# A change to a kernel

A Trainium2 kernel in raw Bass. Each change is traced through the code before it is run; then its result is given, and at the end why.

## The inputs

From the reference program:

~~~python
D_MODEL = 1024
BATCH = 1
SEQ = 1024
DEPTH = 2
GRID_W = 64
CTX_LEN = 256
N_EVEN = (DEPTH + 1) // 2
N_ODD = DEPTH // 2
MOD_CHUNKS = 6
EPS = 1e-6
CHUNK = 128
GMLP_GROUP_W = 128
D_GMLP = D_MODEL // 2
GMLP_GROUPS = D_GMLP // GMLP_GROUP_W
FOURIER_GROUP_W = 128
D_FOURIER = D_MODEL // 2
FOURIER_GROUPS = D_FOURIER // FOURIER_GROUP_W
EVEN_IN = 2 * D_GMLP + D_FOURIER
EVEN_MIX = D_GMLP + D_FOURIER
HEAD_DIM = 64
N_HEADS = (D_MODEL // 2) // HEAD_DIM
N_KV_HEADS = 2
Q_PER_KV = N_HEADS // N_KV_HEADS
WINDOW = 128
ATT_BLOCK = 128
AXIS_DIM = HEAD_DIM // 2
ROPE_BASE = 10000.0
D_CONV = D_MODEL // 2
CONV_WIDTH = 3
Q_W = N_HEADS * HEAD_DIM
KV_W = N_KV_HEADS * HEAD_DIM
ODD_SPLITS = (Q_W, Q_W + KV_W, Q_W + 2 * KV_W, Q_W + 2 * KV_W + D_CONV, Q_W + 2 * KV_W + 2 * D_CONV)
ODD_IN = Q_W + 2 * KV_W + 3 * D_CONV
ODD_MIX = Q_W + D_CONV
N_EXPERTS = 64
TOP_K = 6
D_EXPERT = 256
D_SHARED = 256
ROUTED_SCALE = 2.5
EXPERT_BLOCK = 128
_drawn_inputs = setup_inputs
def setup_inputs(seed: int = 0) -> dict:
    key = jax.random.key(seed)
    k = jax.random.split(key, 26)
    d = D_MODEL
    def nrm(kk, shape, scale):
        return jax.random.normal(kk, shape, jnp.float32) * scale
    return {
        "x": nrm(k[0], (BATCH, SEQ, d), 1.0),
        "c": nrm(k[1], (BATCH, d), 1.0),
        "ctx": nrm(k[2], (BATCH, CTX_LEN, d), 1.0),
        "c_ctx": nrm(k[3], (d,), 1.0),
        "ada_w": nrm(k[4], (DEPTH, d, MOD_CHUNKS * d), 0.01),
        "ada_b": nrm(k[5], (DEPTH, MOD_CHUNKS * d), 0.02),
        "norm1_g": 1.0 + nrm(k[6], (DEPTH, d), 0.02),
        "norm2_g": 1.0 + nrm(k[7], (DEPTH, d), 0.02),
        "ev_w_in": nrm(k[8], (N_EVEN, d, EVEN_IN), d ** -0.5),
        "ev_w_s": nrm(k[9], (N_EVEN, GMLP_GROUPS, CHUNK, CHUNK), CHUNK ** -0.5),
        "ev_b_s": 1.0 + nrm(k[10], (N_EVEN, GMLP_GROUPS, CHUNK), 0.02),
        "ev_w_out": nrm(k[11], (N_EVEN, EVEN_MIX, d), EVEN_MIX ** -0.5),
        "od_w_in": nrm(k[12], (N_ODD, d, ODD_IN), d ** -0.5),
        "od_q_norm_g": 1.0 + nrm(k[13], (N_ODD, HEAD_DIM), 0.02),
        "od_k_norm_g": 1.0 + nrm(k[14], (N_ODD, HEAD_DIM), 0.02),
        "od_sink": nrm(k[15], (N_ODD, N_HEADS), 0.5),
        "od_conv_w": nrm(k[16], (N_ODD, CONV_WIDTH, D_CONV), CONV_WIDTH ** -0.5),
        "od_w_out": nrm(k[17], (N_ODD, ODD_MIX, d), ODD_MIX ** -0.5),
        "router_w": nrm(k[18], (DEPTH, d, N_EXPERTS), d ** -0.5),
        "router_b": nrm(k[19], (DEPTH, N_EXPERTS), 0.01),
        "exp_w_gate": nrm(k[20], (DEPTH, N_EXPERTS, d, D_EXPERT), d ** -0.5),
        "exp_w_up": nrm(k[21], (DEPTH, N_EXPERTS, d, D_EXPERT), d ** -0.5),
        "exp_w_down": nrm(k[22], (DEPTH, N_EXPERTS, D_EXPERT, d), D_EXPERT ** -0.5),
        "sh_w_gate": nrm(k[23], (DEPTH, d, D_SHARED), d ** -0.5),
        "sh_w_up": nrm(k[24], (DEPTH, d, D_SHARED), d ** -0.5),
        "sh_w_down": nrm(k[25], (DEPTH, D_SHARED, d), D_SHARED ** -0.5),
    }
def setup_inputs(seed=0):
    import zlib
    import numpy as np
    out = dict(_drawn_inputs(seed))
    spreads = {}
    factors = {'ctx': 4.28,
     'c_ctx': 2.861,
     'norm1_g': 3.633,
     'ev_b_s': 5.468,
     'od_q_norm_g': 49.982,
     'od_k_norm_g': 48.606,
     'od_sink': 8.0,
     'norm2_g': 3.302}
    for name, (base, spread) in spreads.items():
        noise = np.random.default_rng([zlib.crc32(name.encode()), seed]).standard_normal(out[name].shape)
        drawn = base * np.exp(spread * noise) if base else spread * noise
        out[name] = __import__('jax').numpy.asarray(drawn.astype(out[name].dtype))
    for name, factor in factors.items():
        out[name] = (out[name] * factor).astype(out[name].dtype)
    return out
~~~

## The kernel

This version passes the check below. Parts that the changes do not touch are left out, as marked.

~~~python
from contextlib import ExitStack
import numpy as np
import concourse.bass as bass
from concourse import mybir
F32, BF16, I32, U32 = mybir.dt.float32, mybir.dt.bfloat16, mybir.dt.int32, mybir.dt.uint32
ALU = mybir.AluOpType
ACT = mybir.ActivationFunctionType
AX = mybir.AxisListType
ds = bass.ds
P = 128
D = 1024
KT = D // P
SEQ, CTX = 1024, 256
LT, CT = SEQ // P, CTX // P
NT = LT + CT
TOK = SEQ + CTX
# ... lines 17 to 19 left out
HEADS, KVH, DH = 8, 2, 64
QW, KVW = HEADS * DH, KVH * DH
ODD_IN = QW + 2 * KVW + 3 * HALF
ROPE = DH // 4
NE, TOPK, DE = 64, 6, 256
SCALE_ROUTED = 2.5
# ... lines 26 to 32 left out
UNIT = P // 2
HALF_Y = TOK
NBLK = blocks_bound(TOK)
TABLE = NBLK + 4
# ... lines 37 to 44 left out
class Machine:
    def __init__(self, nc, ctx, io):
        self.nc, self.ctx, self.io, self.sems = nc, ctx, io, {}
        def sb(name, shape, dt=F32):
            return ctx.enter_context(nc.sbuf_tensor(name, shape, dt))
        self.ht = sb("ht", [P, KT * TOK])
        self.arena = sb("arena", [P, W_COLS + KT * TOK])
        self.w = self.arena[:, 0:W_COLS]
        self.mx = self.arena[:, W_COLS:W_COLS + KT * TOK]
        self.bc = sb("bc", [P, 4 * D])
        self.gt = sb("gt", [P, 2 * D])
        self.st = sb("st", [P, 2 * D])
        self.kv = sb("kv", [P, NT * 2 * KVW])
        self.ident = sb("ident", [P, P])
        self.ones = sb("ones", [P, P], BF16)
        self.before = sb("before", [P, P], BF16)
        self.iota_e = sb("iota_e", [P, NE])
        self.iota_unit = sb("iota_unit", [P, 2])
        self.iota_rank = sb("iota_rank", [P, 2])
        self.band = sb("band", [P, 3 * P])
# ... lines 65 to 71 stand in the diff
        self.regs = self.kv[0:1, 1024:1024 + 4 * P + 2].bitcast(I32)
        self.ps = ctx.enter_context(nc.psum_tensor("ps", [P, 8 * BANK], F32))
# ... lines 74 to 77 left out
        self.h2 = dram("h2", [TOK, D])
# ... lines 79 to 82 left out
    def sem(self, name):
        if name not in self.sems:
            self.sems[name] = self.ctx.enter_context(self.nc.semaphore(name))
# ... lines 86 to 94 left out
def settle(eng, sem):
    eng.sem_inc(sem)
def bcast(row, parts=P):
# ... lines 98 to 103 stand in the diff
        self.mine = []
    def signals(self, stage, names):
        return [self.own(f"{stage}_{name}") for name in names.split()]
# ... lines 107 to 115 left out
    def dve(self, dve):
        pass
    def pe(self, pe):
        pass
class Setup(Stage):
    def __init__(self, m):
        super().__init__(m)
        self.made, self.loaded = self.signals("setup", "made loaded")
    def sync(self, sp):
        m, io = self.m, self.m.io
# ... lines 126 to 153 left out
class Modulation(Stage):
# ... lines 155 to 157 left out
    COLS = MOD // GROUPS
    def __init__(self, m, layer):
        super().__init__(m)
        self.product, self.rows, self.ready, self.stored = self.signals("mod", "product rows ready stored")
        self.layer = layer
        self.slab = [self.own(f"weights_part{i}") for i in range(self.RING)]
# ... lines 164 to 167 left out
        m, io, L = self.m, self.m.io, self.layer
# ... lines 169 to 186 left out
        m, te = self.m, self.nc.tensor
# ... lines 188 to 195 left out
    def dve(self, dve):
        m, v = self.m, self.nc.vector
        row = m.ht[:, 0:self.COLS]
        dve.wait_ge(self.rows, 16 * 2 * self.GROUPS)
        dve.wait_ge(self.product, KT)
        v.tensor_tensor(row, m.ps[:, 0:self.COLS], m.mx[:, 0:self.COLS], ALU.add)
        dve.drain()
        for g in range(self.GROUPS):
            c = slice(2 * BANK, 3 * BANK) if g % 2 == 0 else slice(0, BANK)
            part = row[32 * g:32 * g + 32, c]
            last = v.scalar_tensor_tensor(part, part, 1.0, m.mx[32 * g:32 * g + 32, self.COLS:self.COLS + BANK],
                                          ALU.add, ALU.mult)
        last.then_inc(self.ready, 1)
class NormIn(Stage):
    def __init__(self, m, layer):
        super().__init__(m)
        self.mods, self.x_new, self.squared, self.varied, self.rooted = self.signals("norm", "mods x_new squared varied rooted")
        self.hready, self.transposed, self.hta, self.htd = self.signals("norm", "hready transposed hta htd")
        self.rows, self.rows_out = self.signals("in", "rows rows_out")
        self.layer = layer
        self.xl = [self.own(f"in_x{i}") for i in range(2)]
        self.xs = [self.own(f"in_xs{i}") for i in range(2)]
        self.wl = self.own(f"in_w")
        if layer == 0:
            self.win, self.cols, self.tiles = EVEN_IN, [(HALF, HALF)], range(NT)
        else:
            self.win, self.cols, self.tiles = ODD_IN, [(0, QW), (QW, 2 * KVW)], range(NT)
# ... lines 223 to 237 left out
        m, io, L = self.m, self.m.io, self.layer
        win = io["ev_w_in" if L == 0 else "od_w_in"][0].rearrange("(p k) n -> p k n", k=KT)
        for i, (row, seg) in enumerate(((0, 1), (0, 0), (1, 1), (1, 0))):
# ... lines 241 to 339 left out
        m, te = self.m, self.nc.tensor
# ... lines 341 to 364 left out
        last = te.transpose(m.ps[:, bank * BANK + k * P:bank * BANK + (k + 1) * P], by_slab[:, k, :], m.ident[:, :])
# ... lines 366 to 368 left out
    def __init__(self, m):
        super().__init__(m)
        self.ws, self.wst, self.wst_sb, self.gelu_v, self.stats = self.signals("mix", "ws wst wst_sb gelu_v stats")
        self.std, self.vn, self.product, self.done, self.spatial = self.signals("mix", "std vn product done spatial")
        self.gated, self.bias, self.zero, self.zeroed = self.signals("mix", "gated bias zero zeroed")
    def sync(self, sp):
        m, io = self.m, self.m.io
# ... lines 376 to 394 left out
        m, te = self.m, self.nc.tensor
# ... lines 396 to 420 left out
        for q, (_, slab, c0, n) in enumerate(self.chunks()):
# ... lines 422 to 454 left out
        bias = m.st[:, 0:512].rearrange("p (g n) -> p g n", g=4)
# ... lines 456 to 464 left out
    def __init__(self, m, out):
        super().__init__(m)
        self.out = out
        self.channel_in = self.own("mix_channel_in")
        self.tables, self.channel, self.spread_a, self.spread_d, self.cosine = self.signals("mix", "tables channel spread_a spread_d cosine")
        self.sine, self.sin_sb, self.folded, self.ctx_sum, self.ctx_out = self.signals("mix", "sine sin_sb folded ctx_sum ctx_out")
    def sync(self, sp):
        m, io = self.m, self.m.io
# ... lines 473 to 481 left out
        m, te = self.m, self.nc.tensor
# ... lines 483 to 512 left out
        small = m.w[:, 8704:8704 + CT * 512].rearrange("p (t s n) -> p t s n", t=CT, s=2)
# ... lines 514 to 534 left out
    def dve(self, dve):
        m, v, H = self.m, self.nc.vector, self.H
        for t in range(NT):
            dve.wait_ge(self.channel, t + 1)
            v.tensor_copy(self.spectrum(t)[:, 512:1024], m.bank(2 * (t % 2) + 1)).then_inc(self.spread_d, 1)
        for g in range(4):
            out = m.mx[:, (4 + g) * TOK:(4 + g) * TOK + SEQ]
            cosines, sines = m.bank(3 * (g % 2)), m.st[:, (g % 2) * 512:(g % 2 + 1) * 512]
            dve.wait_ge(self.cosine, g + 1)
            dve.wait_ge(self.sin_sb, g + 1)
            v.tensor_tensor(out[:, 0:H], cosines, sines, ALU.subtract)
            v.tensor_copy(out[:, H:H + 1], m.bank(3 * (g % 2) + 2, 1))
            v.tensor_tensor(out[:, SEQ - 1:H:-1], cosines[:, 1:H], sines[:, 1:H], ALU.add).then_inc(self.folded, 1)
# ... lines 548 to 553 left out
    def __init__(self, m, own, layer):
        self.m, self.nc, self.layer = m, m.nc, layer
        self.product, self.rows, self.passed, self.evacuated = (own(f"side_{x}") for x in ("product", "rows", "passed", "evacuated"))
        self.ready, self.stored = own("side_ready"), own("side_stored")
        self.chunk = [own(f"side_chunk{i}") for i in range(self.RING)]
# ... lines 559 to 566 left out
        m, io, L, g = self.m, self.m.io, self.layer, self.nc.gpsimd
        bias = io["ada_b"][L].rearrange("(q g n) -> g q n", q=3, g=4)
# ... lines 569 to 589 left out
        m, te = self.m, self.nc.tensor
# ... lines 591 to 609 left out
        last = v.scalar_tensor_tensor(part[half, :], part[half, :], 1.0, self.gain()[half, :], ALU.add, ALU.mult)
        if q == 2:
            last.then_inc(self.ready, 1)
class MixOut(Stage):
    def __init__(self, m, layer, tiles):
        super().__init__(m)
        self.mods, self.x_new, self.squared, self.varied, self.rooted = self.signals("norm", "mods x_new squared varied rooted")
        self.hready, self.transposed, self.hta, self.htd = self.signals("norm", "hready transposed hta htd")
        self.wl, self.product, self.gated_y, self.logit, self.logit_out = self.signals("out", "wl product gated_y logit logit_out")
        self.layer, self.tiles = layer, tiles
        self.wout_at, self.hrow_at = self.W_OUT[layer], self.W_HROW[layer]
        self.router_at, self.junk_at = self.wout_at + KT * D, self.hrow_at + 2 * D
        self.xl = [self.own(f"out_x{i}") for i in range(2)]
# ... lines 623 to 625 left out
        self.shared_w = m.sem("route_shared_w")
    def logit_bank(self, t):
        c = 6 * BANK + (t % 2) * NE
        return self.m.ps[:, c:c + NE]
# ... lines 630 to 641 left out
    def load_weights(self, sp):
        m, io, L = self.m, self.m.io, self.layer
# ... lines 644 to 654 left out
    def prefetch_shared(self, sp):
        m, io, L = self.m, self.m.io, self.layer
        for part in expert_parts(m, SHARED_AT[L], io["sh_w_gate"][L], io["sh_w_up"][L], io["sh_w_down"][L]):
            sp.dma_start(*part).then_inc(self.shared_w, 16)
    def sync(self, sp):
        m, io, L = self.m, self.m.io, self.layer
        for i, (row, seg) in enumerate(((0, 4), (0, 3), (1, 4), (1, 3))):
            sp.dma_start(m.bc[:, i * D:(i + 1) * D],
                         bcast(m.modrow[L, row, seg * D:(seg + 1) * D])).then_inc(self.mods, 16)
# ... lines 664 to 669 stand in the diff
                tok = slice(t * P, (t + 1) * P)
# ... lines 671 to 692 left out
    def act(self, act):
        m, a = self.m, self.nc.scalar
        n = self.tiles
        for t in range(n + 2):
# ... lines 697 to 703 left out
            if 1 <= t <= n:
                u = t - 1
                act.wait_ge(self.transposed, u + 1)
                a.copy(self.ht_part(u, 0), m.bank(4).rearrange("p (k n) -> p k n", k=4)).then_inc(self.hta, 1)
# ... lines 708 to 722 stand in the diff
                        self.side.take(dve, q)
            if t < n:
                c = 0 if t < LT else 1
                dve.wait_ge(self.product, t + 1)
# ... lines 727 to 742 left out
                v.tensor_tensor(self.hrow(t), self.hrow(t), m.bc[:, (2 * c + 1) * D:(2 * c + 2) * D],
                                ALU.add).then_inc(self.hready, 1)
            if t >= 1:
# ... lines 746 to 751 stand in the diff
        pe.wait_ge(self.wl, 64 if self.layer else 32)
# ... lines 753 to 783 left out
class OddProjections(Stage):
# ... lines 785 to 790 left out
    def __init__(self, m):
        super().__init__(m)
        self.tables, self.means, self.std, self.product, self.gin_out = self.signals("mix", "tables means std product gin_out")
        self.z_out, self.out_done = self.signals("mix", "z_out out_done")
    def sync(self, sp):
        m, io = self.m, self.m.io
# ... lines 797 to 813 left out
        m, te = self.m, self.nc.tensor
# ... lines 815 to 926 left out
class Attention(Stage):
    UNITS = LT * HEADS // KVH
# ... lines 929 to 943 left out
        self.pt_d, self.product, self.r_made, self.r_sb, self.o_out = self.signals("mix", "pt_d product r_made r_sb o_out")
# ... lines 945 to 978 left out
    def small(self, i, n):
        o = self.SMALL_AT + (i % 4) * 10 + 2 * n
        return self.m.ht[:, o:o + 2]
# ... lines 982 to 984 left out
        m, io = self.m, self.m.io
# ... lines 986 to 998 left out
        m, te = self.m, self.nc.tensor
# ... lines 1000 to 1004 left out
        def score(i):
            t, j = divmod(i, 4)
            n, first = self.band_width(t), self.key_tiles(t)[0]
            lhs = [self.qt(t)[h * DH:(h + 1) * DH, j, :] for h in range(KVH)]
            for h in range(KVH):
                te.matmul(m.bank(h, n), lhs[h], self.kt(h, first, n), start=True, stop=True)
            for h in range(KVH):
                last = te.matmul(m.bank(2 + h, CTX), lhs[h], self.kt(h, LT, CTX), start=True, stop=True)
            last.then_inc(self.scored, 1)
# ... lines 1014 to 1125 left out
    def dve(self, dve):
# ... lines 1127 to 1132 left out
        mask = m.band[:, :]
# ... lines 1134 to 1139 left out
        for s in range(self.UNITS + 2):
            t, j = divmod(s, 4)
            if s < self.UNITS:
                n = self.band_width(t)
                at = P if t == 0 else 0
# ... lines 1145 to 1165 left out
            if s >= 2:
                i = s - 2
                if len(self.groups[i]) == 3:
                    dve.wait_ge(self.turned, self.upto[i])
                    if i // 4 >= 2:
                        dve.wait_ge(self.product, i // 4 - 1)
                    self.take_group(v.tensor_copy, i, 2).then_inc(self.pt_d, 1)
                if j == 3 and t >= 1:
# ... lines 1174 to 1191 stand in the diff
        self.scattered = m.sem(f"route_scattered_{layer}")
        self.layer, self.n, self.experts = layer, tiles, experts
    def gt(self, at, n):
        return self.m.gt[:, at:at + n]
    def table_rows(self):
# ... lines 1197 to 1209 stand in the diff
        sp.wait_ge(self.expert_out, 64)
        sp.dma_start(m.regs[0:1, 0:4 * P], m.block_expert.rearrange("c b -> (c b)").unsqueeze(0)).then_inc(self.regs_in, 16)
        sp.wait_ge(self.regs_in, 16)
# ... lines 1213 to 1221 left out
    def multiply(self, engine, t):
        st = self.m.st
        return engine.tensor_tensor(st[:, D + 512:D + 768], st[:, D:D + 256], st[:, D + 256:D + 512], ALU.mult)
    def pool(self, pool):
# ... lines 1226 to 1228 left out
        ent = self.gt(self.ENT, n * TOPK * 2).bitcast(I32).rearrange("p (i c) -> p i c", c=2)
# ... lines 1230 to 1232 left out
        for t in range(self.ON_POOL):
            pool.wait_ge(self.silu_done, 2 * t + 2)
            if t:
                pool.wait_ge(self.h_t, t)
            self.multiply(g, t).then_inc(self.h_made, 1)
        pool.wait_ge(self.default_stored, 16)
        pool.wait_ge(self.placed, 1)
# ... lines 1240 to 1245 stand in the diff
        m, te, n = self.m, self.nc.tensor, self.n
        w = m.arena[:, SHARED_AT[self.layer]:SHARED_AT[self.layer] + SLOT]
        def turn_h(t):
            pe.wait_ge(self.h_made, t + 1)
# ... lines 1250 to 1252 left out
        def down(t):
# ... lines 1254 to 1258 left out
        for t in range(n):
# ... lines 1260 to 1264 left out
            if t:
                down(t - 1)
            if t == 1:
                self.ranks(pe)
        turn_h(n - 1)
# ... lines 1270 to 1287 stand in the diff
                act.wait_ge(self.down, t)
            a.copy(m.st[:, D + 768:D + 1024], m.bank(2, 256)).then_inc(self.ht_sb, 1)
        def y_out(t):
# ... lines 1291 to 1297 stand in the diff
        for t in range(n):
            if t:
                h_out(t - 1)
            act.wait_ge(self.gate_up, t + 1)
            if t:
                act.wait_ge(self.h_made, t)
            a.activation(m.st[:, D:D + 256], m.bank(t % 2)[:, 0:256], ACT.Silu).then_inc(self.silu_done, 1)
            a.copy(m.st[:, D + 256:D + 512], m.bank(t % 2)[:, 256:512]).then_inc(self.silu_done, 1)
# ... lines 1306 to 1365 stand in the diff
        pad, pend, pstart = self.gt(self.PAD, NE), self.gt(self.PEND, NE), self.gt(self.PSTART, NE)
        filled, incl = self.gt(self.FILLED, NE), self.gt(self.INCL, NE)
        v.tensor_scalar(cnt, counts, float(UNIT - 1), None, ALU.add)
# ... lines 1369 to 1373 left out
        v.tensor_scalar(filled, pad, 0.0, None, ALU.is_gt)
        v.tensor_tensor_scan(pend, self.gt(self.ONES, NE), pad, 0.0, ALU.mult, ALU.add)
        dve.drain()
# ... lines 1377 to 1388 stand in the diff
        v.tensor_scalar(blk, dest, 7, None, ALU.logical_shift_right)
        dve.drain()
        v.tensor_copy(row, blk)
        dve.drain()
# ... lines 1393 to 1402 stand in the diff
        units, as_int = self.gt(self.UNITS, 4), self.gt(self.UNITS_I, 4).bitcast(I32)
        last, ends = self.gt(self.LASTRANK, 1), self.gt(self.LASTRANK + 1, 2).bitcast(I32)
        for i in range(2):
            v.tensor_scalar(below[i], pend, m.iota_unit[:, i:i + 1], None, ALU.is_le)
# ... lines 1407 to 1418 left out
        v.tensor_scalar(units[:, 2:3], units[:, 2:3], float(NE - 1), None, ALU.min)
        v.tensor_scalar(units[:, 3:4], units[:, 3:4], float(UNIT), None, ALU.add)
# ... lines 1421 to 1427 stand in the diff
    cut = lambda o, k: m.arena[:, ds(at + o, n)].rearrange("p (k n) -> p k n", k=k)
    return [(cut(0, KT), gate.rearrange("(p k) n -> p k n", k=KT)),
            (cut(n, KT), up.rearrange("(p k) n -> p k n", k=KT)),
            (cut(2 * n, 2), down.rearrange("(p k) n -> p k n", k=2))]
def gate_up_product(te, bank, tile, w):
    both = w.rearrange("p (h k n) -> p k h n", h=2, k=KT)
    for k in range(KT):
        last = te.matmul(bank.rearrange("p (h n) -> p h n", h=2), tile(k), both[:, k], start=(k == 0), stop=(k == KT - 1))
# ... lines 1436 to 1438 left out
def down_product(te, m, h_t, w, bank):
    down = w.rearrange("p (k n) -> p k n", k=2)
# ... lines 1441 to 1445 left out
class Experts(Stage):
    def __init__(self, m, layer, tiles):
        super().__init__(m)
        self.index, self.x_t, self.gate_up = self.signals("moe", "index x_t gate_up")
        self.silu_done, self.h_made, self.h_t, self.ht_sb, self.down = self.signals("moe", "silu_done h_made h_t ht_sb down")
        self.y_d, self.y_free, self.pool_settled = self.signals("moe", "y_d y_free pool_settled")
        self.held_gu, self.held_d = self.signals("moe", "held_gu held_d")
        self.layer, self.nblk = layer, blocks_bound(tiles * P)
        self.w_gu = [self.own(f"moe_w{i}") for i in range(RING)]
        self.w_down = [self.own(f"weights_part{i}") for i in range(RING)]
        self.xl = [m.sem(f"moe_rows{i}_{layer}") for i in range(2)]
        self.added = m.sem(f"moe_added_{layer}")
    def weights(self, e, slot):
        io, L = self.m.io, self.layer
        return expert_parts(self.m, self.at(slot), *(
            io[f"exp_w_{s}"][L, ds(e, 1)].rearrange("o r n -> (o r) n") for s in ("gate", "up", "down")))
    def at(self, rank):
        return ((rank + FIRST_SLOT[self.layer]) % RING) * SLOT
# ... lines 1464 to 1473 left out
    def rank(self, eng, unit, b):
        return eng.value_load(self.m.regs[0:1, ds(unit * P + b, 1)], min_val=0, max_val=NE - 1)
    def loaded(self, eng, rank, sems, count):
        for slot in range(RING):
            eng.wait_ge(sems[slot], ((rank + (RING - slot)) // RING) * count + 1)
    def held(self, parity):
        return self.m.ht[:, parity * 2 * KT * DE:(parity + 1) * 2 * KT * DE]
# ... lines 1481 to 1494 left out
    def sync(self, sp):
# ... lines 1496 to 1527 left out
        for slot in range(RING):
            loads = (NE - slot + RING - 1) // RING
            sp.wait_ge(self.w_gu[slot], 32 * loads + 1)
            sp.wait_ge(self.w_down[slot], 16 * loads + 1)
    def rows(self, parity):
# ... lines 1533 to 1551 stand in the diff
            pool.sem_inc(self.y_free)
            settle(pool, self.pool_settled)
            g.indirect_dma_start(out=m.y[self.layer], out_offset=bass.IndirectOffsetOnAxis(ap=m.index[:, at:at + 1], axis=0),
# ... lines 1555 to 1565 stand in the diff
        pool.wait_ge(self.index, final + 5)
        scatter(final, 2, 10)
        pool.wait_ge(self.added, 16 * final + 16)
        for parity in range(2):
            pool.wait_ge(self.xl[parity], ((final + (5 - parity)) // 2) * 64)
        settle(pool, self.pool_settled)
    def pe(self, pe):
        m, te = self.m, self.nc.tensor
# ... lines 1574 to 1582 left out
        def down(b, rank):
# ... lines 1584 to 1587 left out
            ring = m.arena[:, ds(w + 2 * KT * DE, 2 * D)].rearrange("p (k n) -> p k n", k=2)
            held = self.held_down().rearrange("p (k n) -> p k n", k=2)
# ... lines 1590 to 1596 left out
        def body(b, parity, first):
            if not first:
                turn_h(b - 1)
            rank = self.rank(pe, 0, b)
# ... lines 1601 to 1603 left out
            ring = m.arena[:, ds(w, 2 * KT * DE)].rearrange("p (h k n) -> p k h n", h=2, k=KT)
            held = self.held(parity).rearrange("p (h k n) -> p k h n", h=2, k=KT)
# ... lines 1606 to 1610 left out
            last.then_inc(self.gate_up, 1)
            if not first:
                down(b - 1, self.rank(pe, 0, b - 1))
        final = self.blocks(pe, body)
        turn_h(final)
# ... lines 1616 to 1621 stand in the diff
            act.wait_ge(self.h_t, b + 1)
            act.wait_ge(self.down, b + 1)
            a.copy(m.st[:, D + 512:D + 768], m.bank(3, 256)).then_inc(self.ht_sb, 1)
        def hold_down(b):
            rank = self.rank(act, 1, b)
# ... lines 1627 to 1640 stand in the diff
                hold_down(b - 1)
# ... lines 1642 to 1686 stand in the diff
            if not first:
                y_out(b - 1, 1 - parity)
        final = self.blocks(dve, body)
        v.tensor_copy(m.index[:, 10:11], m.rows_of[:, ds(final + 4, 1), 4:5].rearrange("p b c -> p (b c)")).then_inc(self.index, 1)
        y_out(final, 2, True)
class Output(Stage):
    ON_POOL = (2, 5, 7)
    def __init__(self, m):
        super().__init__(m)
        self.scaled_d, self.scaled_p, self.ready_d, self.ready_p = self.signals("final", "scaled_d scaled_p ready_d ready_p")
        self.out_done = self.own("final_out")
        self.yl = [self.own(f"final_y{t}") for t in range(LT)]
        self.gl = self.own("final_gate")
# ... lines 1700 to 1705 left out
    def gate(self):
# ... lines 1707 to 1734 left out
    def dve(self, dve):
        m, v = self.m, self.nc.vector
        dve.wait_ge(self.gl, 16)
        for i, t in enumerate(x for x in range(LT) if x not in self.ON_POOL):
            dve.wait_ge(self.yl[t], 48)
            v.tensor_tensor(self.y(t), self.y(t), self.y2(t), ALU.add).then_inc(self.scaled_d, 1)
            dve.wait_ge(self.scaled_d, 2 * i + 1)
            v.tensor_tensor(self.y(t), self.y(t), self.gate(), ALU.mult).then_inc(self.scaled_d, 1)
            dve.wait_ge(self.scaled_d, 2 * i + 2)
            v.tensor_tensor(self.x(t), self.x(t), self.y(t), ALU.add).then_inc(self.ready_d, 1)
def build(nc, io, upto=99):
# ... lines 1746 to 1748 left out
        experts = [Experts(m, 0, NT), Experts(m, 1, LT)]
# ... lines 1750 to 1799 left out
    small = (np.stack([c, -s], 1) / np.sqrt(CTX * n)).reshape(CT, P, 2 * CTX).transpose(1, 0, 2).reshape(P, -1)
# ... lines 1801 to 1811 left out
def kernel(**inputs):
# ... lines 1813 to 1817 left out
    io = {name: nc.dram_tensor(name, a.shape, mybir.dt.from_np(a.dtype), kind="ExternalInput").ap()
          for name, a in arrays.items()}
    io["out"] = nc.dram_tensor("out", (1, SEQ, D), F32, kind="ExternalOutput").ap()
    build(nc, io)
    return run_bass_kernel_spmd(nc, [arrays], core_ids=[0]).results[0]["out"]
~~~

## The check

Each version is built for the chip and then run in the instruction-level simulator with its race detector on. The run must end, and the outputs must be finite and agree with the reference within bounds. A version can fail by a data race, a semaphore race, a deadlock, NaN or inf, wrong values, a read of memory that it has not written, or a refusal by the build. The simulator fills memory that was never written with NaN and refuses most reads of bytes that still belong to an earlier tile.

## Change 1, to the kernel above

~~~diff
--- before.py
+++ after.py
@@ -65,7 +65,7 @@
         self.cond = sb("cond", [P, KT, 32])
         self.ss = sb("ss", [P, NT])
         self.rstd = sb("rstd", [P, NT])
-        self.logits = self.kv[:, 0:NT * NE].rearrange("p (t e) -> p t e", e=NE)
+        self.choice = Choice(self)
         self.slots = sb("slots", [P, TABLE, 2], I32)
         self.index = self.kv[:, NT * NE:NT * NE + 12].bitcast(I32)
         self.rows_of = self.kv[:, 1552:1552 + 5 * TABLE].bitcast(I32).rearrange("p (b c) -> p b c", c=5)
@@ -98,6 +98,58 @@
     return row.partition_broadcast(parts)
 def along(ap, axis, shape):
     return ap.unsqueeze(axis).broadcast_to(shape)
+class Choice:
+    BIAS, MX8, IX8, IXF, GATE, SUM = 0, 64, 144, 224, 284, 344
+    def __init__(self, m):
+        self.m = m
+        self.slab = m.mx.rearrange("p (k t n) -> p k t n", k=KT, n=P)
+    def small(self, at, n):
+        return self.m.kv[:, at:at + n]
+    def score(self, t):
+        return self.slab[:, 3, t, 0:NE]
+    def biased(self, t):
+        return self.slab[:, 3, t, NE:2 * NE]
+    def mask(self, t):
+        return self.slab[:, 3, t, NE:NE + NE // 2].bitcast(BF16)
+    def place(self, tiles):
+        return self.slab[:, 4, 0:tiles, 0:NE]
+    def gates(self, n):
+        return self.small(self.GATE, n)
+    def of_tile(self, v, t):
+        m, slab = self.m, self.slab
+        pairs = lambda k: slab[:, k:k + TOPK // 2, t, :].rearrange("p k (h e) -> p k h e", h=2)
+        over = lambda row: row.unsqueeze(1).unsqueeze(1).broadcast_to([P, TOPK // 2, 2, NE])
+        mx8, ix8 = self.small(self.MX8 + 8 * t, 8), self.small(self.IX8 + 8 * t, 8).bitcast(U32)
+        ixf, gate = self.small(self.IXF + TOPK * t, TOPK), self.small(self.GATE + TOPK * t, TOPK)
+        total = self.small(self.SUM + t, 1)
+        v.tensor_tensor(self.biased(t), self.score(t), self.small(self.BIAS, NE), ALU.add)
+        v.drain()
+        v.max(mx8, self.biased(t))
+        v.drain()
+        v.max_index(ix8, mx8, self.biased(t))
+        v.drain()
+        v.tensor_copy(ixf, ix8[:, 0:TOPK])
+        v.drain()
+        v.tensor_tensor(pairs(0), over(m.iota_e[:, :]),
+                        ixf.rearrange("p (k h) -> p k h", h=2).unsqueeze(3).broadcast_to([P, TOPK // 2, 2, NE]), ALU.is_equal)
+        v.drain()
+        both = slab[:, 4, t, :]
+        v.tensor_tensor(both, slab[:, 0, t, :], slab[:, 1, t, :], ALU.add)
+        v.tensor_tensor(pairs(5), pairs(0), over(self.score(t)), ALU.mult)
+        v.drain()
+        v.tensor_tensor(both, both, slab[:, 2, t, :], ALU.add)
+        v.tensor_reduce(gate.rearrange("p (k h) -> p k h", h=2), pairs(5), AX.X, ALU.add)
+        v.drain()
+        mask = v.tensor_tensor(self.mask(t), both[:, 0:NE], both[:, NE:2 * NE], ALU.add)
+        v.tensor_reduce(total, gate, AX.X, ALU.add)
+        v.drain()
+        v.tensor_scalar(total, total, 1e-20, None, ALU.add)
+        v.drain()
+        v.reciprocal(total, total)
+        v.drain()
+        v.tensor_scalar(gate, gate, total, None, ALU.mult)
+        v.drain()
+        return mask
 class Stage:
     def __init__(self, m):
         self.m, self.nc = m, m.nc
@@ -664,6 +716,7 @@
         for row in range(2):
             sp.dma_start(m.gt[:, row * D:(row + 1) * D],
                          bcast(m.modrow[L, row, 2 * D:3 * D])).then_inc(self.mods, 16)
+        sp.dma_start(m.choice.small(m.choice.BIAS, NE), bcast(io["router_b"][L])).then_inc(self.mods, 16)
         n = self.tiles
         for t in range(n + 1):
             if t < n:
@@ -708,15 +761,18 @@
             if t >= 2:
                 u = t - 2
                 act.wait_ge(self.logit, u + 1)
-                a.copy(m.logits[:, u, :], self.logit_bank(u)).then_inc(self.logit_out, 1)
+                a.activation(m.choice.score(u), self.logit_bank(u), ACT.Sigmoid).then_inc(self.logit_out, 1)
     def ht_part(self, t, half):
         m = self.m
         return m.ht[:, half * 4 * TOK:(half + 1) * 4 * TOK].rearrange("p (k n) -> p k n", k=4)[:, :, t * P:(t + 1) * P]
     def dve(self, dve):
         m, v = self.m, self.nc.vector
         n = self.tiles
-        dve.wait_ge(self.mods, 96)
+        dve.wait_ge(self.mods, 112)
         for t in range(n + 1):
+            if t >= 3:
+                dve.wait_ge(self.logit_out, t - 2)
+                m.choice.of_tile(v, t - 3)
             if self.side:
                 for q in range(3):
                     if t == 3 * (q + 1):
@@ -746,6 +802,8 @@
                 u = t - 1
                 dve.wait_ge(self.transposed, u + 1)
                 v.tensor_copy(self.ht_part(u, 1), m.bank(5).rearrange("p (k n) -> p k n", k=4)).then_inc(self.htd, 1)
+        dve.wait_ge(self.logit_out, n - 1)
+        m.choice.of_tile(v, n - 2)
     def pe(self, pe):
         m, te = self.m, self.nc.tensor
         n = self.tiles
@@ -1174,18 +1232,17 @@
                     o_out(t - 1)
         o_out(LT - 1)
 class Route(Stage):
-    BIAS, MX8, IX8, IXF, GK, GS, DK, CNT, PAD, PEND, PSTART, EB, ENT = (
-        0, 64, 144, 224, 284, 344, 354, 414, 478, 542, 606, 670, 680)
+    GK, DK, CNT, PAD, PEND, PSTART, EB, ENT = (
+        284, 354, 414, 478, 542, 606, 670, 680)
     ONES = 800
     JUNK = 864
-    SIG, SEL, OH, PR, MASKF, MASKB = 0, 640, 1280, 5120, 8960, 9600
     DROW, DBLK = 930, 990
     FILLED, INCL, LE, UNITS, UNITS_I, LASTRANK = 1056, 1120, 1184, 1440, 1444, 1448
     ON_POOL = 3
     def __init__(self, m, layer, tiles, experts):
         super().__init__(m)
-        self.shared_w, self.bias, self.gate_up, self.silu_done, self.h_made = self.signals("route", "shared_w bias gate_up silu_done h_made")
-        self.h_t, self.ht_sb, self.down, self.y_sb, self.sig = self.signals("route", "h_t ht_sb down y_sb sig")
+        self.shared_w, self.tabled, self.gate_up, self.silu_done, self.h_made = self.signals("route", "shared_w tabled gate_up silu_done h_made")
+        self.h_t, self.ht_sb, self.down, self.y_sb = self.signals("route", "h_t ht_sb down y_sb")
         self.mask, self.ranked, self.default_made, self.default_stored, self.placed = self.signals("route", "mask ranked default_made default_stored placed")
         self.table, self.expert_out, self.regs_in = self.signals("route", "table expert_out regs_in")
         self.ys = [self.own(f"route_y{i}") for i in range(2)]
@@ -1197,13 +1254,12 @@
         return self.m.slot_table.rearrange("(p b) c -> p (b c)", b=TABLE)
     def sync(self, sp):
         m, io, L, n = self.m, self.m.io, self.layer, self.n
-        sp.dma_start(self.gt(self.BIAS, NE), bcast(io["router_b"][L])).then_inc(self.bias, 16)
         sp.wait_ge(self.default_made, 1)
         sp.dma_start(self.table_rows(), m.slots[:, :, :].rearrange("p b c -> p (b c)")).then_inc(self.default_stored, 16)
         for slot in range(RING):
             sp.sem_inc(self.experts.w_gu[slot])
             sp.sem_inc(self.experts.w_down[slot])
-        sp.wait_ge(self.placed, 1)
+        sp.wait_ge(self.tabled, 1)
         for c in range(4):
             sp.dma_start(m.block_expert[c:c + 1, :].rearrange("o b -> b o"),
                          self.gt(self.UNITS_I + c, 1).bitcast(I32)).then_inc(self.expert_out, 16)
@@ -1240,6 +1296,7 @@
         for i in range(n * TOPK):
             g.indirect_dma_start(out=m.slot_table, out_offset=bass.IndirectOffsetOnAxis(
                 ap=self.gt(self.DK + i, 1).bitcast(I32), axis=0), in_=ent[:, i, :], in_offset=None).then_inc(self.scattered, 16)
+        self.experts.first_rows(pool)
     def h_tile(self, t):
         return lambda k: self.m.ht[:, k * TOK + t * P:k * TOK + (t + 1) * P]
     def pe(self, pe):
@@ -1270,18 +1327,15 @@
         down(n - 1)
     def ranks(self, pe):
         m, te, n = self.m, self.nc.tensor, self.n
-        mask = m.mx[:, self.MASKB:self.MASKB + n * NE // 2].bitcast(BF16)
         pe.wait_ge(self.mask, 1)
         for t in range(n + 1):
             out = m.ps[:, 6 * BANK + t * NE:6 * BANK + (t + 1) * NE]
             for u in range(min(t + 1, n)):
-                last = te.matmul(out, m.before[:, :] if u == t else m.ones[:, :], mask[:, u * NE:(u + 1) * NE],
+                last = te.matmul(out, m.before[:, :] if u == t else m.ones[:, :], m.choice.mask(u),
                                  start=(u == 0), stop=(u == min(t, n - 1)))
         last.then_inc(self.ranked, 1)
     def act(self, act):
         m, a, n = self.m, self.nc.scalar, self.n
-        a.activation(m.mx[:, self.SIG:self.SIG + n * NE], m.logits[:, 0:n, :].rearrange("p t e -> p (t e)"),
-                     ACT.Sigmoid).then_inc(self.sig, 1)
         def h_out(t):
             act.wait_ge(self.h_t, t + 1)
             if t:
@@ -1291,7 +1345,7 @@
             act.wait_ge(self.down, t + 1)
             if t >= 2:
                 act.wait_ge(self.ys[t % 2], 16 * (t // 2))
-            y = m.bc[:, (t % 2) * D:(t % 2 + 1) * D]
+            y = m.bc[:, 3 * D:4 * D] if t % 2 else m.st[:, 0:D]
             a.copy(y, m.ps[:, 3 * BANK:5 * BANK]).then_inc(self.y_sb, 1)
             act.wait_ge(self.y_sb, t + 1)
             act.dma_start(m.y[self.layer][t * P:(t + 1) * P, :], y).then_inc(self.ys[t % 2], 16)
@@ -1306,60 +1360,16 @@
             if t:
                 y_out(t - 1)
         h_out(n - 1)
+        self.experts.hold(act, 0, 0)
         y_out(n - 1)
     def dve(self, dve):
         m, v, n = self.m, self.nc.vector, self.n
         N = n * TOPK
-        mx = lambda at, k: m.mx[:, at:at + k]
+        c = m.choice
+        c.of_tile(v, n - 1).then_inc(self.mask, 1)
         dve.wait_ge(self.default_made, 1)
-        dve.wait_ge(self.sig, 1)
-        dve.wait_ge(self.bias, 16)
-        v.tensor_tensor(mx(self.SEL, n * NE).rearrange("p (t e) -> p t e", e=NE),
-                        mx(self.SIG, n * NE).rearrange("p (t e) -> p t e", e=NE),
-                        along(self.gt(self.BIAS, NE), 1, [P, n, NE]), ALU.add)
-        dve.drain()
-        for t in range(n):
-            v.max(self.gt(self.MX8 + 8 * t, 8), mx(self.SEL + t * NE, NE))
-        dve.drain()
-        for t in range(n):
-            v.max_index(self.gt(self.IX8 + 8 * t, 8).bitcast(U32), self.gt(self.MX8 + 8 * t, 8), mx(self.SEL + t * NE, NE))
-        dve.drain()
-        v.tensor_copy(self.gt(self.IXF, N).rearrange("p (t k) -> p t k", k=TOPK),
-                      self.gt(self.IX8, 8 * n).bitcast(U32).rearrange("p (t k) -> p t k", k=8)[:, :, 0:TOPK])
-        dve.drain()
-        onehot = mx(self.OH, N * NE).rearrange("p (i e) -> p i e", e=NE)
-        product = mx(self.PR, N * NE).rearrange("p (i e) -> p i e", e=NE)
-        v.tensor_tensor(onehot, along(m.iota_e[:, :], 1, [P, N, NE]), along(self.gt(self.IXF, N), 2, [P, N, NE]), ALU.is_equal)
-        dve.drain()
-        maskf = mx(self.MASKF, n * NE)
-        chosen = mx(self.OH, N * NE).rearrange("p (t k e) -> p t k e", k=TOPK, e=NE)
-        sums = mx(self.PR, N * NE // 2).rearrange("p (t k e) -> p t k e", k=TOPK // 2, e=NE)
-        v.tensor_tensor(sums, chosen[:, :, 0:3, :], chosen[:, :, 3:6, :], ALU.add)
-        dve.drain()
-        maskf = maskf.rearrange("p (t e) -> p t e", e=NE)
-        v.tensor_tensor(maskf, sums[:, :, 0, :], sums[:, :, 1, :], ALU.add)
-        dve.drain()
-        v.tensor_tensor(mx(self.MASKB, n * NE // 2).bitcast(BF16).rearrange("p (t e) -> p t e", e=NE), maskf,
-                        sums[:, :, 2, :], ALU.add).then_inc(self.mask, 1)
-        dve.drain()
-        def picked(table, at):
-            v.tensor_tensor(product.rearrange("p (t k) e -> p t k e", k=TOPK), onehot.rearrange("p (t k) e -> p t k e", k=TOPK),
-                            table.rearrange("p (t e) -> p t e", e=NE).unsqueeze(2).broadcast_to([P, n, TOPK, NE]), ALU.mult)
-            dve.drain()
-            v.tensor_reduce(self.gt(at, N), product, AX.X, ALU.add)
-            dve.drain()
-        picked(mx(self.SIG, n * NE), self.GK)
-        gk = self.gt(self.GK, N).rearrange("p (t k) -> p t k", k=TOPK)
-        v.tensor_reduce(self.gt(self.GS, n), gk, AX.X, ALU.add)
-        dve.drain()
-        v.tensor_scalar(self.gt(self.GS, n), self.gt(self.GS, n), 1e-20, None, ALU.add)
-        dve.drain()
-        v.reciprocal(self.gt(self.GS, n), self.gt(self.GS, n))
-        dve.drain()
-        v.tensor_tensor(gk, gk, along(self.gt(self.GS, n), 2, [P, n, TOPK]), ALU.mult)
-        dve.drain()
         ent = self.gt(self.ENT, N * 2).rearrange("p (i c) -> p i c", c=2)
-        v.tensor_scalar(ent[:, :, 1], self.gt(self.GK, N), SCALE_ROUTED, None, ALU.mult)
+        v.tensor_scalar(ent[:, :, 1], c.gates(N), SCALE_ROUTED, None, ALU.mult)
         dve.wait_ge(self.ranked, 1)
         counts = m.ps[:, 6 * BANK + n * NE:6 * BANK + (n + 1) * NE]
         cnt = self.gt(self.CNT, NE).bitcast(I32)
@@ -1377,12 +1387,18 @@
         v.tensor_tensor_scan(incl, self.gt(self.ONES, NE), filled, 0.0, ALU.mult, ALU.add)
         v.tensor_tensor(pstart, pend, pad, ALU.subtract)
         dve.drain()
-        v.tensor_tensor(mx(self.SEL, n * NE).rearrange("p (t e) -> p t e", e=NE),
+        v.tensor_tensor(c.place(n),
                         m.ps[:, 6 * BANK:6 * BANK + n * NE].rearrange("p (t e) -> p t e", e=NE),
                         along(pstart, 1, [P, n, NE]), ALU.add)
         dve.drain()
-        self.pass_tables(dve, pad, pend, filled, incl)
-        picked(mx(self.SEL, n * NE), self.GK)
+        pairs = lambda k: c.slab[:, k, 0:n, :].rearrange("p t (h e) -> p t h e", h=2)
+        for k in range(TOPK // 2):
+            v.tensor_tensor(pairs(5 + k), pairs(k), c.place(n).unsqueeze(2).broadcast_to([P, n, 2, NE]), ALU.mult)
+        dve.drain()
+        at = self.gt(self.GK, N).rearrange("p (t k) -> p t k", k=TOPK)
+        for k in range(TOPK // 2):
+            v.tensor_reduce(at[:, :, 2 * k:2 * k + 2], pairs(5 + k), AX.X, ALU.add)
+        dve.drain()
         dest, row, blk = self.gt(self.DK, N).bitcast(I32), self.gt(self.DROW, N), self.gt(self.DBLK, N).bitcast(I32)
         v.tensor_copy(dest, self.gt(self.GK, N))
         dve.drain()
@@ -1393,10 +1409,13 @@
         v.tensor_scalar(row, row, float(1 - P * TABLE), None, ALU.mult)
         dve.drain()
         v.scalar_tensor_tensor(dest, self.gt(self.GK, N), float(TABLE), row, ALU.mult, ALU.add).then_inc(self.placed, 1)
+        self.pass_tables(dve, pad, pend, filled, incl)
         for t in range(self.ON_POOL, n):
             dve.wait_ge(self.silu_done, 2 * t + 2)
             dve.wait_ge(self.h_t, t)
             self.multiply(v, t).then_inc(self.h_made, 1)
+        dve.wait_ge(self.table, 16)
+        self.experts.first_lists(dve)
     def pass_tables(self, dve, pad, pend, filled, incl):
         m, v = self.m, self.nc.vector
         below = [self.gt(self.LE + i * NE, NE) for i in range(4)]
@@ -1421,7 +1440,7 @@
         dve.drain()
         v.tensor_copy(as_int, units)
         dve.drain()
-        v.tensor_scalar(as_int[:, 3:4], as_int[:, 3:4], 7, None, ALU.logical_shift_right)
+        v.tensor_scalar(as_int[:, 3:4], as_int[:, 3:4], 7, None, ALU.logical_shift_right).then_inc(self.tabled, 1)
         dve.drain()
 def expert_parts(m, at, gate, up, down):
     n = KT * DE
@@ -1533,19 +1552,23 @@
         return self.m.bc[:, parity * D:(parity + 1) * D]
     def rows_t(self, parity):
         return self.m.bc[:, (2 + parity) * D:(3 + parity) * D]
+    def fetch(self, pool, b, parity):
+        m, g = self.m, self.nc.gpsimd
+        h2 = m.h2.rearrange("t (a n) -> (t a) n", a=4)
+        pool.wait_ge(self.index, b + 1)
+        if not isinstance(b, int) or b >= 2:
+            pool.wait_ge(self.x_t, b - 1)
+        settle(pool, self.pool_settled)
+        for c in range(4):
+            at = 5 * parity + c
+            g.indirect_dma_start(out=self.rows(parity)[:, c * 256:(c + 1) * 256], out_offset=None, in_=h2,
+                                 in_offset=bass.IndirectOffsetOnAxis(ap=m.index[:, at:at + 1], axis=0),
+                                 bounds_check=4 * TOK - 1, oob_is_err=False).then_inc(self.xl[parity], 16)
+    def first_rows(self, pool):
+        self.fetch(pool, 0, 0)
+        self.fetch(pool, 1, 1)
     def pool(self, pool):
         m, g = self.m, self.nc.gpsimd
-        h2 = m.h2.rearrange("t (a n) -> (t a) n", a=4)
-        def fetch(b, parity):
-            pool.wait_ge(self.index, b + 1)
-            if not isinstance(b, int) or b >= 2:
-                pool.wait_ge(self.x_t, b - 1)
-            settle(pool, self.pool_settled)
-            for c in range(4):
-                at = 5 * parity + c
-                g.indirect_dma_start(out=self.rows(parity)[:, c * 256:(c + 1) * 256], out_offset=None, in_=h2,
-                                     in_offset=bass.IndirectOffsetOnAxis(ap=m.index[:, at:at + 1], axis=0),
-                                     bounds_check=4 * TOK - 1, oob_is_err=False).then_inc(self.xl[parity], 16)
         def scatter(b, tile, at):
             pool.wait_ge(self.y_d, b + 1)
             wait_some(pool, self.added, 16 * b)
@@ -1555,11 +1578,9 @@
                                  in_=self.y_tile(tile), in_offset=None, compute_op=ALU.add,
                                  bounds_check=2 * HALF_Y - 1, oob_is_err=False).then_inc(self.added, 16)
         pool.sem_inc(self.y_free)
-        fetch(0, 0)
-        fetch(1, 1)
-        fetch(2, 0)
+        self.fetch(pool, 2, 0)
         def body(b, parity, first):
-            fetch(b + 3, 1 - parity)
+            self.fetch(pool, b + 3, 1 - parity)
             if not first:
                 scatter(b - 1, 1 - parity, 5 * (1 - parity) + 4)
         final = self.blocks(pool, body)
@@ -1616,6 +1637,14 @@
         down(final, self.rank(pe, 0, final))
     def gate(self, b):
         return self.m.slots[:, ds(b, 1), 1:2].rearrange("p b c -> p (b c)").bitcast(F32)
+    def hold(self, act, b, parity):
+        m, a = self.m, self.nc.scalar
+        rank = self.rank(act, 1, b)
+        self.loaded(act, rank, self.w_gu, 32)
+        halves = lambda w: w.rearrange("p (h k n) -> p k h n", h=2, k=2)
+        ring, held = halves(m.arena[:, ds(self.at(rank), 2 * KT * DE)]), halves(self.held(parity))
+        for k in range(2):
+            a.copy(held[:, k], ring[:, k]).then_inc(self.held_gu, 1)
     def act(self, act):
         m, a = self.m, self.nc.scalar
         def h_out(b):
@@ -1627,14 +1656,6 @@
             self.loaded(act, rank, self.w_down, 16)
             act.wait_ge(self.down, b + 1)
             a.copy(self.held_down(), m.arena[:, ds(self.at(rank) + 2 * KT * DE, 2 * D)]).then_inc(self.held_d, 1)
-        def hold(b, parity):
-            rank = self.rank(act, 1, b)
-            self.loaded(act, rank, self.w_gu, 32)
-            halves = lambda w: w.rearrange("p (h k n) -> p k h n", h=2, k=2)
-            ring, held = halves(m.arena[:, ds(self.at(rank), 2 * KT * DE)]), halves(self.held(parity))
-            for k in range(2):
-                a.copy(held[:, k], ring[:, k]).then_inc(self.held_gu, 1)
-        hold(0, 0)
         def body(b, parity, first):
             if not first:
                 h_out(b - 1)
@@ -1642,45 +1663,48 @@
             act.wait_ge(self.gate_up, b + 1)
             wait_some(act, self.h_made, b)
             a.activation(m.st[:, D:D + 256], m.bank(0)[:, 0:256], ACT.Silu).then_inc(self.silu_done, 1)
-            hold(b + 1, 1 - parity)
+            self.hold(act, b + 1, 1 - parity)
         final = self.blocks(act, body)
         h_out(final)
         hold_down(final)
-    def dve(self, dve):
+    def turn_rows(self, dve, b, parity):
+        dve.wait_ge(self.xl[parity], 32 * (b - parity) + 64)
+        self.nc.vector.transpose(self.rows_t(parity).rearrange("p (k c j) -> p c k j", k=KT, c=4),
+                                 self.rows(parity).rearrange("p (c i k) -> p c k i", c=4, k=KT)).then_inc(self.x_t, 1)
+    def next_index(self, b, parity):
+        m = self.m
+        self.nc.vector.tensor_copy(m.index[:, 5 * parity:5 * parity + 5],
+                                   m.rows_of[:, ds(b, 1), :].rearrange("p b c -> p (b c)")).then_inc(self.index, 1)
+    def first_lists(self, dve):
         m, v = self.m, self.nc.vector
-        def turn_rows(b, parity):
-            dve.wait_ge(self.xl[parity], 32 * (b - parity) + 64)
-            v.transpose(self.rows_t(parity).rearrange("p (k c j) -> p c k j", k=KT, c=4),
-                        self.rows(parity).rearrange("p (c i k) -> p c k i", c=4, k=KT)).then_inc(self.x_t, 1)
         def lists(blocks):
             for a in range(4):
                 for c in range(4):
                     v.tensor_scalar(m.rows_of[32 * a:32 * a + 32, blocks, c], m.slots[32 * c:32 * c + 32, blocks, 0],
                                     2, a, ALU.logical_shift_left, ALU.bitwise_or)
-        def index(b, parity):
-            v.tensor_copy(m.index[:, 5 * parity:5 * parity + 5],
-                          m.rows_of[:, ds(b, 1), :].rearrange("p b c -> p (b c)")).then_inc(self.index, 1)
+        v.memset(m.rows_of[:, 0:4, 4:5], 0)
+        lists(slice(0, 4))
+        dve.drain()
+        self.next_index(0, 0)
+        self.next_index(1, 1)
+        v.tensor_copy(m.rows_of[0:UNIT, 4:TABLE, 4], m.slots[0:UNIT, 0:TABLE - 4, 0])
+        v.tensor_scalar(m.rows_of[UNIT:P, 4:TABLE, 4], m.slots[UNIT:P, 0:TABLE - 4, 0], HALF_Y, None, ALU.add)
+        lists(slice(4, TABLE))
+        dve.drain()
+        self.turn_rows(dve, 0, 0)
+    def dve(self, dve):
+        m, v = self.m, self.nc.vector
         def y_out(b, tile, last=False):
             dve.wait_ge(self.down, b + 2)
             if not last:
                 dve.wait_ge(self.y_free, b + 1)
             v.tensor_scalar(self.y_tile(tile), m.ps[:, 4 * BANK:6 * BANK], self.gate(b), None, ALU.mult).then_inc(self.y_d, 1)
-        v.memset(m.rows_of[:, 0:4, 4:5], 0)
-        lists(slice(0, 4))
-        dve.drain()
-        index(0, 0)
-        index(1, 1)
-        v.tensor_copy(m.rows_of[0:UNIT, 4:TABLE, 4], m.slots[0:UNIT, 0:TABLE - 4, 0])
-        v.tensor_scalar(m.rows_of[UNIT:P, 4:TABLE, 4], m.slots[UNIT:P, 0:TABLE - 4, 0], HALF_Y, None, ALU.add)
-        lists(slice(4, TABLE))
-        dve.drain()
-        turn_rows(0, 0)
-        index(2, 0)
+        self.next_index(2, 0)
         def body(b, parity, first):
             wait_some(dve, self.gate_up, b)
-            turn_rows(b + 1, 1 - parity)
+            self.turn_rows(dve, b + 1, 1 - parity)
             wait_some(dve, self.y_free, b)
-            index(b + 3, 1 - parity)
+            self.next_index(b + 3, 1 - parity)
             dve.wait_ge(self.silu_done, b + 1)
             wait_some(dve, self.h_t, b)
             v.tensor_tensor(m.st[:, D + 256:D + 512], m.st[:, D:D + 256], m.bank(0)[:, 256:512], ALU.mult).then_inc(self.h_made, 1)
~~~

### Trace

1. The diff in order.
- `m.logits` (kv 0:640) goes; `Choice` puts bias, top-8, indices, gates and sums in kv 0:354, and score, mask, one-hot rows and place in `mx` slabs.
- MixOut.sync adds a bias DMA on `mods`. MixOut.act writes Sigmoid to `score(u)`. MixOut.dve waits 112 and runs `of_tile` per tile.
- Route loses `bias` and `sig` and gains `tabled`. SP waits `tabled` before the unit tables.
- Route.pool ends with `first_rows`, gathers into bc 0:2D.
- Route.pe reads `choice.mask(u)`.
- Route.act changes its y buffers to st 0:D and bc 3D:4D, and calls `experts.hold(act, 0, 0)` before `y_out(n - 1)`.
- Route.dve runs the last `of_tile`, slab products, `placed`, then `pass_tables` and `first_lists`.
- Experts' pool, act and dve lose the same prologue pieces.

2. Space in kv. It has NT*2*KVW = 10*256 = 2560 columns. Choice ends at 344+10 = 354, `index` is 640:652, `regs` 1024:1538, and `rows_of` starts at 1552. These are disjoint. Does 112 fit `mods`? Four bc rows plus two gt rows give 96, and the bias gives 16 more: 112. This closes.

3. Does Choice overwrite mixer output still needed? Score u lands in slab 3, tile u, columns 0:64, after `logit` u+1, which comes downstream of the product of tile u. `of_tile(t - 3)` waits `logit_out` t-2. At t=3 that is 1, so tile 0 is finished; at t=10 it is 8, tile 7. The tail waits n-1 = 9 and does tile 8; Route does tile 9. Every slab access names its own tile. PE's product operands and the hidden placement of other data in `mx` are not printed; the printed ordering holds.

4. Inside `of_tile`: biased occupies slab 3 columns 64:128 and is read by `max` and `max_index` before the mask overwrites 64:96. Pair k holds choices 2k and 2k+1 in halves 0 and 1. `both` adds slabs 0, 1, 2, and the mask adds its two halves, giving the sum of six one-hots. Slabs 5:8 hold products, and the reduce gives gates in order. Dependent instructions have a drain between them; `total` and `gate` likewise. The mask read by PE in Route follows `mask` for the last tile; `of_tile` returns that very instruction. Earlier tiles rest on the boundary between stages.

5. Route positions. `place` is slab 4, 0:64, written after `ranked`, by which time `both` is dead. For k=0..2, products go to slabs 5..7 and `at[:, :, 2k:2k+2]` is filled; for layer 0 the last pair fills choices 4 and 5 of all ten tiles. The drains stand between. GATE in kv and GK in gt are different tensors. Values agree.

6. Is the later `pass_tables` covered? SP now waits `tabled`, raised by the shift that finishes `as_int`. Columns 0:3 of UNITS_I come from the preceding copy, drained before the shift. This closes.

7. Early gathers. `fetch(0)` waits `index` 1 and `fetch(1)` waits 2, raised by `next_index` in `first_lists`, after `table` 16 and a drain. Destination bc 0:2D is no longer a y buffer, and `turn_rows` writes bc 2D:3D, also clear of bc 3D. `turn_rows(0)` waits `xl[0]` for 64, which is four gathers. Pool reaches `first_rows` after issuing the scatters, with no dependency back on a later DVE instruction. No cycle appears in the printed lines; who raises `table` is left out.

8. Is `ht` free for `hold`? `held(0)` is ht 0:4096, which holds the shared expert's tiles. `h_out(n - 1)` waits `h_t` n, raised by `turn_h(n - 1)`, which PE issues after the last gate/up product; the Trainium skill says matmuls complete in program order. Closed.

9. Are the registers' bytes ready for `hold`? Its first action is `rank = self.rank(act, 1, b)`, a `value_load` of `m.regs[0:1, 128]`, that is, kv partition 0. The writer is SP's `sp.dma_start(m.regs[0:1, 0:4 * P], ...).then_inc(self.regs_in, 16)`, and the printed wait on `regs_in` is SP's. Previously `hold(0, 0)` stood in Experts.act, in the stage after Route.

10. Could another wait on ACT cover it? Its Route waits before `hold` are on `gate_up`, `h_made`, `h_t`, `down` and `ys`. For n=10 the last is `h_t` 10. That needs `h_made` 10, DVE's multiply for t=9. That multiply follows `pass_tables`, so it follows `tabled`, but `tabled` only lets SP begin: four DMAs to `block_expert`, `expert_out` 64, then the `regs` DMA. DVE waits neither `expert_out` nor `regs_in` before the multiplies. So ACT's load and the DMA write both descend from `tabled` with no edge between them.

11. Could `loaded` supply the edge? It waits `w_gu[slot]` for ((0+RING-slot)//RING)*32+1, so 33 for slot 0, but its threshold argument is the rank already loaded, so it runs after the `value_load`. The unprinted lines 1213 to 1221 are SP's, and a wait on SP does not hold ACT. `rank`, `hold`, `loaded` and all of Route.act's body are printed, and none has the wait.

12. Effects. The cell holds old kv floats until the DMA lands, so an early load could also give a rank out of 0..63. The race detector needs only the missing order, on every schedule. The same gap stands for layer 1 with n=8.

13. Weighing: the choice arithmetic, slab reuse, bc regions and `tabled` split close. The unordered pair on `m.regs`, ACT's load against SP's DMA, stays open and is met first. The forecast is a data race, with a small chance that the detector does not track register loads.

Verdict before the run: it fails with a data race (chance of passing: 12 in 100).

### Result

The version failed with a data race.

~~~text
RaceCondition: Single-core race (core 0)
READ(kv) without proper synchronization with prior op WRITE(kv) that updates route_regs_in to 16, but this READ only waited on route_regs_in >= 0. The prior op is SDMA packets on HWDGE queue of SP (qSPDynamicHW) engines 0 (#110 on engine 0).
Prior Instruction I-336 :  SP DMACopy wait:S[route_expert_out]>=64 out=[dt.int32@kv_set+1024:[[2560, 1], [1, 512]]] in=[dt.int32@block_expert_set:[[512, 1], [1, 512]]] queue=qSPDynamicHW mode=Copy oob_is_err=True cce_op=AluOpType.bypass single_packet=False ant_dge_precooked=True  update:S[route_regs_in]+=16
Current Instruction I-4003 : ACT TensorLoad out=[R[Activation_tmp_load_kv_4002]] in=[dt.int32@kv_set+1152:[[2560, 1], [1, 1]]] 
~~~

## Trying a fix

Steps 9 to 11 found this fault. The message pairs I-4003, ACT's load at `kv_set+1152`, that is 1024 + 128, with SP's I-336 over 512 columns from 1024. ACT waited on `route_regs_in` for only 0. It needs the full 16 before `hold`.

~~~diff
--- before.py
+++ after.py
@@ -1361,4 +1361,5 @@
                 y_out(t - 1)
         h_out(n - 1)
+        act.wait_ge(self.regs_in, 16)
         self.experts.hold(act, 0, 0)
         y_out(n - 1)
~~~

The full count of 16 puts ACT's load after the `regs` DMA, in both layers. The printed chain from `tabled` through `expert_out` to `regs_in` needs nothing that ACT does later, so the wait closes no printed cycle. `fetch` and `first_lists` load no register. The open risk is the wait in `loaded`: SP likely starts the first weights in left-out lines of Route, otherwise a deadlock may show. A pass is more likely. Chance of passing: 70 in 100.

The patched version passed the check.

The pass confirms that one wait on ACT cures the fault and closes no cycle, the deadlock that the forecast feared; that SP starts the first weights in Route was a guess at left-out lines. A chip did not run the patched version. The early `hold` stays, but it and `y_out(n - 1)` behind it now wait for the `regs` DMA. No other printed place needs the same mend.

## Why change 1 failed

The deciding rule comes from the message and from the Trainium skill's DMA page: data has landed only once the full 16 has arrived, and the engine that reads must be ordered after that count. Before the change SP's own wait stood in Route and the load in the next stage, so the stage boundary, whose code is not printed, likely ordered them.

A chip is exposed too: a stale word could become the rank, select the wrong ring slot and give wrong wait thresholds. How often the load would win is not run.

The trace in hindsight. Steps 9 to 11 decided it. Two details of step 10 are false. Its list of ACT's waits before `hold` misses `y_sb`, which `y_out` waits for and ACT's own copy raises, so it adds no edge to `regs_in`. And the last wait on ACT before `hold` is not `h_t` 10 but `down` 9, which `h_out(9)` makes right after it; PE issues `down(8)` before `turn_h(9)`, so that wait adds no edge to `regs_in` and the conclusion stands. The result settles the doubt of step 13 whether the detector follows register loads: it does. Step 3 left the placement of other data in `mx` open, step 7 on the unprinted line that raises `table`, and step 11 on SP's unprinted lines; the patched version, which adds only the wait, shows that none of them fails the check. Step 4 is wrong that the masks of the earlier tiles rest on the stage boundary: the drains in each `of_tile` already put them before the increment of `mask`. What does rest on that unprinted boundary is the score of the last tile, which ACT writes in MixOut and DVE reads in Route with no printed wait on `logit_out`; step 3 did not say so. The trace named no second fault.

To carry over. When work is moved to before a stage boundary that it used to follow, list every operand it reads, `value_load` of a register table included. For each, find what orders the reading engine after the completion of the write: for a DMA, for example, that engine's own wait for the full count, or its wait on a signal that another engine raises after such a wait.
